# A change to a kernel

A Trainium2 kernel in raw Bass. Each change is traced through the code before it is run; then its result is given, and at the end why.

## The inputs

From the reference program:

~~~python
D_MODEL = 1024
BATCH = 1
SEQ = 1024
DEPTH = 1
HEAD_DIM = 64
N_Q_HEADS = 8
N_KV_HEADS = 2
GROUP = N_Q_HEADS // N_KV_HEADS
ATTN_WIDTH = N_Q_HEADS * HEAD_DIM
KV_WIDTH = N_KV_HEADS * HEAD_DIM
WINDOW = 128
BLOCK = 128
ROPE_THETA = 10000.0
LRU_WIDTH = D_MODEL // 2
LRU_HEADS = 8
LRU_BLOCK = LRU_WIDTH // LRU_HEADS
LRU_C = 8.0
CONV_WIDTH = 4
N_EXPERTS = 32
TOP_K = 4
D_EXPERT = D_MODEL
SWIGLU_LIMIT = 7.0
SWIGLU_ALPHA = 1.702
MOE_CHUNK = 128
NORM_EPS = 1e-6
NEG_INF = -1e30
IN_SPLITS = (ATTN_WIDTH, KV_WIDTH, KV_WIDTH, LRU_WIDTH, LRU_WIDTH, D_MODEL, D_MODEL)
IN_WIDTH = sum(IN_SPLITS)
kernel_name = "hybrid_swa_sink_rglru_moe_block"
_drawn_inputs = setup_inputs
def setup_inputs(seed: int = 0) -> dict:
    key = jax.random.key(seed)
    ks = jax.random.split(key, 24)
    f32 = jnp.float32
    nrm = lambda k, shape, scale: jax.random.normal(k, shape, f32) * scale
    a0 = jax.random.uniform(ks[9], (DEPTH, LRU_WIDTH), f32, 0.9, 0.999)
    s0 = a0 ** (1.0 / LRU_C)
    lru_lambda = jnp.log(s0) - jnp.log1p(-s0)
    return {
        "x": nrm(ks[0], (BATCH, SEQ, D_MODEL), 1.0),
        "positions": jnp.broadcast_to(jnp.arange(SEQ, dtype=jnp.int32), (BATCH, SEQ)),
        "norm_mix_g": 1.0 + nrm(ks[1], (DEPTH, D_MODEL), 0.02),
        "w_in": nrm(ks[2], (DEPTH, D_MODEL, IN_WIDTH), D_MODEL ** -0.5),
        "conv_w": nrm(ks[3], (DEPTH, CONV_WIDTH, LRU_WIDTH), CONV_WIDTH ** -0.5),
        "conv_b": nrm(ks[4], (DEPTH, LRU_WIDTH), 0.01),
        "w_rg": nrm(ks[5], (DEPTH, LRU_HEADS, LRU_BLOCK, LRU_BLOCK), LRU_BLOCK ** -0.5),
        "b_rg": nrm(ks[6], (DEPTH, LRU_WIDTH), 0.01),
        "w_ig": nrm(ks[7], (DEPTH, LRU_HEADS, LRU_BLOCK, LRU_BLOCK), LRU_BLOCK ** -0.5),
        "b_ig": nrm(ks[8], (DEPTH, LRU_WIDTH), 0.01),
        "lru_lambda": lru_lambda,
        "attn_sinks": nrm(ks[10], (DEPTH, N_Q_HEADS), 0.5),
        "w_attn_o": nrm(ks[11], (DEPTH, ATTN_WIDTH, D_MODEL), ATTN_WIDTH ** -0.5),
        "w_lru_o": nrm(ks[12], (DEPTH, LRU_WIDTH, D_MODEL), LRU_WIDTH ** -0.5),
        "w_out": nrm(ks[13], (DEPTH, D_MODEL, D_MODEL), D_MODEL ** -0.5),
        "norm_ffn_g": 1.0 + nrm(ks[14], (DEPTH, D_MODEL), 0.02),
        "w_router": nrm(ks[15], (DEPTH, D_MODEL, N_EXPERTS), D_MODEL ** -0.5),
        "b_router": nrm(ks[16], (DEPTH, N_EXPERTS), 0.01),
        "w_gate_up": nrm(ks[17], (DEPTH, N_EXPERTS, D_MODEL, 2 * D_EXPERT), D_MODEL ** -0.5),
        "b_gate_up": nrm(ks[18], (DEPTH, N_EXPERTS, 2 * D_EXPERT), 0.01),
        "w_down": nrm(ks[19], (DEPTH, N_EXPERTS, D_EXPERT, D_MODEL), D_EXPERT ** -0.5),
        "b_down": nrm(ks[20], (DEPTH, N_EXPERTS, D_MODEL), 0.01),
        "norm_final_g": 1.0 + nrm(ks[21], (D_MODEL,), 0.02),
    }
def setup_inputs(seed=0):
    import zlib
    import numpy as np
    out = dict(_drawn_inputs(seed))
    spreads = {}
    factors = {'b_rg': 22.093,
     'b_ig': 7.015,
     'attn_sinks': 8.0,
     'b_gate_up': 8.0,
     'b_down': 8.0,
     'norm_final_g': 7.556}
    for name, (base, spread) in spreads.items():
        noise = np.random.default_rng([zlib.crc32(name.encode()), seed]).standard_normal(out[name].shape)
        drawn = base * np.exp(spread * noise) if base else spread * noise
        out[name] = __import__('jax').numpy.asarray(drawn.astype(out[name].dtype))
    for name, factor in factors.items():
        out[name] = (out[name] * factor).astype(out[name].dtype)
    return out
~~~

## The kernel

This version passes the check below. Parts that the changes do not touch are left out, as marked.

~~~python
import concourse.bass as bass
from concourse import mybir
from contextlib import ExitStack
import math
SEQ, D = 1024, 1024
P = 128
NT = SEQ // P
KD = D // P
HALF = 512
N_Q, N_KV, HD = 8, 2, 64
GROUP = N_Q // N_KV
QW, KVW, LW = N_Q * HD, N_KV * HD, D // 2
LM = LW // P
CONV = 4
NE, TOPK = 32, 4
MAXS = 2 * NE
NJ = MAXS + 2
NU = 6
SLOTS = 8
TAIL = 32
QUART = P // TAIL
QC = D // QUART
UNIT = KD * HALF
SHIFT = 4
# ... lines 25 to 31 stand in the diff
PER_GATE = (3, 3, 3, 3, 0, 0, 0, 0)
BRANCH = [("x", m, th) for th in range(2) for m in range(LM)]
for q, m in enumerate((0, 2)):
    BRANCH += [("y", q, 0)] + [(g, m_, th) for m_ in (m, m + 1) for g in ("r", "i") for th in range(2)]
BRANCH += [("y", m, 0) for m in (2, 3)] + [("y", m, 1) for m in range(LM)]
IN_ORDER = ("x", "y", "kv", "q")
FAR = 4096
NEG_INF = -1e30
LRU_C = 8.0
LIMIT, ALPHA = 7.0, 1.702
GLU_LIMIT = LIMIT / (1.0 + math.exp(-LIMIT * ALPHA))
EPS = 1e-6
A_COLS = 6528
TWO_PI_PARTS = (6.28125, 0.00193500518798828125, 3.0199159819562e-07)
MAGIC = 12582912.0
def hybrid_decoder_block(nc, x, positions, norm_mix_g, w_in, conv_w, conv_b, w_rg, b_rg, w_ig, b_ig,
                         lru_lambda, attn_sinks, w_attn_o, w_lru_o, w_out, norm_ffn_g, w_router, b_router,
                         w_gate_up, b_gate_up, w_down, b_down, norm_final_g, inv_freq, out):
    f32, bf16, i32, u32 = mybir.dt.float32, mybir.dt.bfloat16, mybir.dt.int32, mybir.dt.uint32
    ALU, ACT = mybir.AluOpType, mybir.ActivationFunctionType
    AX = mybir.AxisListType.X
    ds = bass.ds
# ... lines 54 to 68 left out
    with ctx:
# ... lines 70 to 81 left out
        ring = sb("ring", [P, SLOTS * UNIT])
# ... lines 83 to 90 left out
        w_hi = over("w_hi", [P, NBUF, 2 * HALF], at_ring, 2 * UNIT)
        w_lo = over("w_lo", [P, NBUF, 2 * HALF], at_ring, 3 * UNIT)
# ... lines 93 to 127 left out
        bias3 = region_s[:, 0:1536].bitcast(bf16)
# ... lines 129 to 150 left out
        sgate = [[take(HALF) for _ in range(2)] for _ in range(2)]
# ... lines 152 to 156 left out
        o_hi, o_lo = pieces("o_hi", OBUF, HALF), pieces("o_lo", OBUF, HALF)
        ow_hi = pieces("ow_hi", 2 * GROUP, P)
        bstage = half_slot(4, 2)[:, 0:3 * D]
# ... lines 160 to 171 left out
        gsig = [take(HALF) for _ in range(2)]
        act_rows = [take(HALF) for _ in range(2)]
        glu = [take(HALF) for _ in range(2)]
# ... lines 175 to 225 left out
        psum = ctx.enter_context(nc.psum_tensor("psum", [P, 8 * HALF], f32))
        def bank(n, count=1):
            return psum[:, n * HALF:(n + count) * HALF]
# ... lines 229 to 247 left out
        gate_mm, sgate_done, merged_done = (sem(n) for n in ("gate_mm", "sgate_done", "merged_done"))
# ... lines 249 to 252 left out
        bias_in, bias_done, filled = sem("bias_in"), sem("bias_done"), sem("filled")
# ... lines 254 to 266 left out
        hi_done, lo_done, sub_mm, rows_lo_done, act_lo_done = (
            sem(n) for n in ("hi_done", "lo_done", "sub_mm", "rows_lo_done", "act_lo_done"))
# ... lines 269 to 289 left out
        def _(sp):
# ... lines 291 to 332 left out
            sp.dma_start(wo_sb[0], w_out_v[:, :, 0:HALF]).then_inc(wo_in[0], 16)
            sp.wait_ge(gate_mm, KD * KD)
            sp.dma_start(wo_sb[1], w_out_v[:, :, HALF:D]).then_inc(wo_in[1], 16)
            sp.wait_ge(o_mm, 16 * KD)
            def unit(i, e):
                col = (0, D, HALF, D + HALF, 0, HALF)[i]
                src = wgu_v if i < 4 else wdn_v
                s_ = src[:, e, :, col:col + HALF] if isinstance(e, int) else (
                    src[:, ds(e, 1), :, col:col + HALF].rearrange("p a k n -> p (a k) n"))
# ... lines 342 to 381 left out
        def _(pe):
# ... lines 383 to 396 left out
            def branch(n):
                kind, m, th = BRANCH[n]
                if n >= 4:
                    pe.wait_ge(branch_out, n - 3)
                cols, toks = slice(m * P, (m + 1) * P), slice(th * HALF, (th + 1) * HALF)
                if kind in ("r", "i"):
                    if kind == "r" and th == 0:
# ... lines 404 to 407 left out
                if kind == "x" and m == 0:
                    pe.wait_ge(hT_lo_done, 4 * (th + 1))
                for k in range(KD):
                    if m == 0 and th == 0:
                        pe.wait_ge(in_lo_done, IN_ORDER.index(kind) * KD + k + 1)
                    last = three(bank(4 + n % 4), hi[:, k, cols], lo[:, k, cols], hT_hi[:, k, toks], hT_lo[:, k, toks],
# ... lines 414 to 424 left out
            def project_kv(b, ks):
# ... lines 426 to 428 left out
                toks = slice(b * P, (b + 1) * P)
# ... lines 430 to 436 left out
            def project_q(b, ks):
                if b >= 1 and ks[0] == 0:
                    pe.wait_ge(rope_q_done, b)
                toks = slice(b * P, (b + 1) * P)
# ... lines 441 to 458 left out
            def scores(b):
# ... lines 460 to 465 left out
                for h in range(GROUP):
                    for at_, width, slot_ in keys:
                        for g in range(N_KV):
                            rows = slice(64 * g, 64 * g + 64)
                            c = h * 2 * P + at_ * P
                            last = mm(bank(2 + 2 * g, 2)[:, c:c + width * P], qT[rows, h, :],
                                      kT[rows, slot_ * P:(slot_ + width) * P], start=True, stop=True)
# ... lines 473 to 483 left out
            def values(b):
                pe.wait_ge(pT_done, 2 * b + 2)
                pe.wait_ge(v_done, b + 1)
                if b < NT - 2:
                    pe.wait_ge(score_read, 2 * (b + 1) + 1)
                else:
                    pe.wait_ge(rope_q_done, NT)
                if b == NT - 1:
                    pe.wait_ge(oT_done, NT - 1)
                for kb in range(2):
                    for g in range(N_KV):
                        last = mm(value_bank(b)[64 * g:64 * g + 64, :], vrow[:, (b + kb) % 4, 64 * g:64 * g + 64],
                                  pT[g][:, kb * HALF:(kb + 1) * HALF], start=(kb == 0), stop=(kb == 1))
                last.then_inc(pv_mm, 1)
            def gate_bank(th, q):
                return bank(2 + 2 * th + q)
            def out_bank(th, q):
                return bank((6 + 2 * th + q) % 8)
            def gate_piece(n):
                j, k = n // KD, n % KD
                first, final = k == 0, k == KD - 1
                hi, lo = g_hi[n % 2], g_lo[j % 2][:, k, :]
                if n == 0:
# ... lines 507 to 512 stand in the diff
                    for th in range(2):
                        mm(gate_bank(th, q), hi[:, cols], hT_lo[:, k, th * HALF:(th + 1) * HALF], start=False, stop=False)
                    for th in range(2):
                        last = mm(gate_bank(th, q), lo[:, cols], hT_hi[:, k, th * HALF:(th + 1) * HALF], start=False, stop=final)
                last.then_inc(gate_mm, 1)
            project_kv(0, range(KD))
            project_q(0, range(KD))
            for s in range(1, NT):
                project_q(s, range(0, 4))
                turn_qk(s - 1)
                project_q(s, range(4, 6))
                if s >= 2:
                    turn_prob(s - 2, 0)
                project_q(s, range(6, KD))
                scores(s - 1)
                project_kv(s, range(0, 4))
                if s >= 2:
                    turn_prob(s - 2, 1)
                project_kv(s, range(4, KD))
                if s >= 2:
                    values(s - 2)
# ... lines 534 to 544 left out
            gate_piece(4)
            values(NT - 1)
            for n in range(5, KD):
                gate_piece(n)
            pe.wait_ge(oT_done, NT)
            pe.wait_ge(lru_done, LM)
            def out_pieces(j, lo_, hi_):
                for p_ in range(16 * j + lo_, 16 * j + hi_):
                    r, th = p_ // 2, p_ % 2
                    k, q = r // 2 % GROUP, r % 2
                    if p_ == 0:
                        pe.wait_ge(pT_done, 2 * NT)
                    if p_ == 16 * j and j >= 1:
                        pe.wait_ge(merged_done, 2 * j)
                    pe.wait_ge(o_lo_done, p_ + 1)
                    lo = (wao_lo, wlo_lo)[q][:, k, j * P:(j + 1) * P]
                    three(out_bank(th, q), ow_hi[r % 8], lo, o_hi[p_ % OBUF], o_lo[p_ % OBUF],
                          k == 0, k == GROUP - 1).then_inc(o_mm, 1)
            for j in range(KD):
                if j == KD - 1:
                    out_pieces(j, 0, 16)
                    break
# ... lines 567 to 574 stand in the diff
            pe.wait_ge(merged_done, 2 * KD)
            def router_T(t):
                pe.wait_ge(h2_done, t + 1)
                if t >= 1:
                    pe.wait_ge(h2T_done, 2 * t - 1)
                for k in range(KD):
                    last = tr(bank(4, 2)[:, k * P:(k + 1) * P], h2[t % 2][:, k * P:(k + 1) * P], ident[:])
                last.then_inc(h2T_mm, 1)
            def router_mm(t):
                pe.wait_ge(h2T_done, 2 * t + 1)
                if t >= 1:
                    pe.wait_ge(logit_done, t)
                for k in range(KD):
                    q = k % QUART
                    last = mm(bank(6)[NE * q:NE * (q + 1), 0:P], wrt[:, k, :], h2T[:, k * P:(k + 1) * P],
                              start=(k < QUART), stop=(k >= QUART))
                last.then_inc(logit_mm, 1)
            def router_sum(t):
                pe.wait_ge(h2T_done, 2 * t + 2)
                mm(bank(6)[:, P:P + NE], part, eq[:], start=True, stop=True).then_inc(logit_mm, 1)
            def rank(t):
                pe.wait_ge(mask_done, t + 1)
# ... lines 597 to 602 left out
            for t in range(NT + 3):
                if t < NT:
# ... lines 605 to 607 left out
                    for half in range(2):
                        if half == 1 and t >= 2:
                            router_mm(t - 2)
                        for k in range(KD):
# ... lines 612 to 614 left out
                            right = slice(k * HALF, (k + 1) * HALF)
# ... lines 616 to 631 left out
                        mm(bank(5)[:, 0:2], first_hot[:, s, :], first_row[:, s, :], start=(s == 0), stop=False)
            for s in range(NT):
                last = mm(bank(1)[:, 0:NE], ones_b[:], mask_b[:, s, :], start=(s == 0), stop=(s == NT - 1))
            last.then_inc(count_mm, 1)
            pe.wait_ge(first_built, 2)
            for s in range(NT - 2, NT):
                last = mm(bank(5)[:, 0:2], first_hot[:, s, :], first_row[:, s, :], start=False, stop=(s == NT - 1))
            last.then_inc(count_mm, 1)
            def rows_turn():
                for k in range(KD):
                    last = tr(bank(6, 2)[:, k * P:(k + 1) * P], rows_g[:, k * P:(k + 1) * P], ident[:])
                last.then_inc(rowsT_mm, 1)
            pe.sem_inc(sub_mm, NBUF)
            pe.sem_inc(tgate_mm)
            pe.sem_inc(tup_mm)
            pe.sem_inc(tdown_mm)
            pe.wait_ge(slot_done, NT)
            pe.wait_ge(rows_in, 16)
            rows_turn()
            pe.wait_ge(columns_done, 1)
            for q in range(4):
                last = tr(bank(0)[0:1, q * P:(q + 1) * P], tab_c[:, q:q + 1], ident[:])
# ... lines 654 to 660 stand in the diff
                    _, _, tail, before, more, _, _ = load_step(pe, j)
                    def bias(dst, i, c, width, rows):
                        return mm(dst, sel_cur[0:96, 0:rows], bias3[0:96, BIAS_COL[i] + c:BIAS_COL[i] + c + width],
                                  start=False, stop=True)
                    def piece(n):
                        i, k0 = sub_unit(n)
                        buf = n % NBUF
                        hi, lo = (rows_hi, rows_lo) if i < 4 else (act_hi, act_lo)
                        pe.wait_ge(hi_done, j * SUBS + n + 1)
                        for q in range(2):
                            ks = slice((k0 + q) * P, (k0 + q + 1) * P)
                            wh = w_hi[:, buf, q * HALF:(q + 1) * HALF]
                            mm(bank(i), hi[:, ks], wh, start=(k0 + q == 0), stop=False)
                            mm(bank(i), lo[:, ks], wh, start=False, stop=False)
                        pe.wait_ge(lo_done, j * SUBS + n + 1)
                        for q in range(2):
                            last = mm(bank(i), hi[:, (k0 + q) * P:(k0 + q + 1) * P], w_lo[:, buf, q * HALF:(q + 1) * HALF],
                                      start=False, stop=False)
                        last.then_inc(sub_mm, 1)
                        if k0 + 2 == KD:
                            if i == 0:
                                pe.wait_ge(sel_ready, j + 1)
                            bias(bank(i), i, 0, HALF, P).then_inc(unit_mm[i], 1)
# ... lines 684 to 692 left out
                    for n in range(SUBS):
                        if n in ACT_T:
                            half = ACT_T.index(n)
# ... lines 696 to 734 left out
        def _(act):
# ... lines 736 to 743 left out
            def hT_high(t):
                act.wait_ge(xT_done, t + 1)
                act.activation(hT_hi[:, :, t * P:(t + 1) * P], bank(2 * (t % 2), 2).rearrange("p (k n) -> p k n", k=KD),
                               ACT.Copy).then_inc(hT_hi_done, 1)
            def in_high(dst, src, arrived):
                act.wait_ge(arrived, 16)
                for k in range(KD):
                    act.activation(dst[:, k, :], src[:, k, :], ACT.Copy, scale=gmix[:, k:k + 1]).then_inc(in_hi_done, 1)
            def branch_copy(n):
                kind, m, th = BRANCH[n]
                act.wait_ge(branch_mm, n + 1)
                if kind in ("r", "i"):
                    dst = xr[:, m, 3 + th * HALF:3 + (th + 1) * HALF] if kind == "r" else igate[:, m, th * HALF:(th + 1) * HALF]
                    act.activation(dst, bank(4 + n % 4), ACT.Sigmoid, bias=(brg if kind == "r" else big)[:, m:m + 1]).then_inc(branch_out, 1)
                else:
                    dst = xr[:, m, 3 + th * HALF:3 + (th + 1) * HALF] if kind == "x" else lruT[:, m, th * HALF:(th + 1) * HALF]
                    act.activation(dst, bank(4 + n % 4), ACT.Copy).then_inc(branch_out, 1)
# ... lines 761 to 806 left out
            def gate_high(n):
# ... lines 808 to 812 left out
                act.activation(g_hi[n % 2], g_sb[j % 2][:, k, :], ACT.Copy, scale=gmix[:, k:k + 1]).then_inc(gate_hi, 1)
            def qkT_out(b):
# ... lines 815 to 817 left out
                act.activation(qT, bank(6), ACT.Copy).then_inc(qkT_done, 1)
                act.activation(kT[:, (b + 1) % 4 * P:((b + 1) % 4 + 1) * P], bank(7)[:, 0:P], ACT.Copy).then_inc(qkT_done, 1)
            def pT_out(b, g):
# ... lines 821 to 823 left out
                act.activation(pT[g], bank(6, 2), ACT.Copy).then_inc(pT_done, 1)
# ... lines 825 to 832 left out
            def oT_out(b):
# ... lines 834 to 836 left out
                act.activation(oT[:, :, b * P:(b + 1) * P], value_bank(b).rearrange("p (h q) -> p h q", h=GROUP),
                               ACT.Copy).then_inc(oT_done, 1)
# ... lines 839 to 857 left out
            gate_high(5)
            pT_out(NT - 1, 1)
            oT_out(NT - 1)
            def weight_high(r):
                j, k, q = r // 8, r // 2 % 4, r % 2
                if r < 2:
                    act.wait_ge((wao_in, wlo_in)[q], (32, 16)[q])
                if r >= 8:
                    act.wait_ge(o_mm, 2 * (r - 8) + 2)
                act.activation(ow_hi[r % 8], (wao_sb, wlo_sb)[q][:, k, j * P:(j + 1) * P], ACT.Copy).then_inc(ow_hi_done, 1)
            def out_high(p_):
                r, th = p_ // 2, p_ % 2
                k, q = r // 2 % 4, r % 2
                if p_ == 0:
                    act.wait_ge(oT_done, NT)
                if p_ >= OBUF:
                    act.wait_ge(o_mm, p_ - OBUF + 1)
                act.activation(o_hi[p_ % OBUF], (oT, lruT)[q][:, k, th * HALF:(th + 1) * HALF], ACT.Copy).then_inc(o_hi_done, 1)
            def sigmoids(j):
                act.wait_ge(gate_mm, KD * (j + 1))
                if j >= 1:
                    act.wait_ge(merged_done, 2 * j)
# ... lines 880 to 885 stand in the diff
            for r in range(1, 8):
                weight_high(r)
            for p_ in range(OBUF):
                out_high(p_)
            for j in range(KD):
                last = j == KD - 1
# ... lines 892 to 898 stand in the diff
                    break
                gate_high((j + 1) * KD + 1)
                for p_ in range(4, 7):
                    out_high(16 * j + p_)
                weight_high(8 * (j + 1))
                weight_high(8 * (j + 1) + 1)
                for k in range(2, KD):
                    gate_high((j + 1) * KD + k)
                    if k < 5:
                        for p_ in range(3 * k + 1, 3 * k + 4):
                            out_high(16 * j + p_)
                    weight_high(8 * (j + 1) + k)
                for p_ in range(OBUF):
                    out_high(16 * (j + 1) + p_)
            def h2T_out(t):
                act.wait_ge(h2T_mm, t + 1)
                if t >= 1:
                    act.wait_ge(logit_mm, 2 * t - 1)
                act.activation(h2T, bank(4, 2), ACT.Copy).then_inc(h2T_done, 1)
            def part_out(t):
                act.wait_ge(logit_mm, 2 * t + 1)
                act.activation(part, bank(6)[:, 0:P], ACT.Copy).then_inc(h2T_done, 1)
            def wo_high(q):
# ... lines 922 to 925 left out
                cols = slice((q % 4) * D, (q % 4 + 1) * D)
                act.activation(wo_hi[half][:, cols], wo_sb[half].rearrange("p k n -> p (k n)")[:, cols],
                               ACT.Copy).then_inc(wo_hi_done, 1)
            def merged_high(t):
# ... lines 930 to 933 left out
                act.activation(m_hi[t % 2][:], merged[:, :, t * P:(t + 1) * P], ACT.Copy).then_inc(m_hi_done, 1)
# ... lines 935 to 939 left out
            merged_high(0)
            for q in range(2, 8):
                wo_high(q)
            merged_high(1)
            for t in range(NT):
                if t >= 2:
                    part_out(t - 2)
                act.wait_ge(x2_done, t + 1)
                if t >= 2:
                    act.wait_ge(h2T_mm, t - 1)
                    act.wait_ge(h2_out[t % 2], 16 * (t // 2))
                act.activation(h2[t % 2], xb[t % 2], ACT.Square, accum_out=ssq[:, 1, t:t + 1]).then_inc(ssq_done, 1)
                act.wait_ge(ssq_done, NT + t + 1)
                act.activation(rms[:, 1, t:t + 1], ssq[:, 1, t:t + 1], ACT.Sqrt, bias=eps[:], scale=1.0 / D).then_inc(rms_done, 1)
                if t + 2 < NT:
                    merged_high(t + 2)
                if t >= 1:
                    h2T_out(t - 1)
                if t >= 3:
                    gate_exp(t - 3)
            part_out(NT - 2)
            h2T_out(NT - 1)
# ... lines 962 to 967 stand in the diff
                i, k0 = sub_unit(n)
                if k0 == 0:
                    wait_reg(act, w_arrived[i], j * 16 + 16)
                act.wait_ge(sub_mm, j * SUBS + n + 1)
                act.activation(w_hi[:, n % NBUF, :], place[i][:, k0 * HALF:(k0 + 2) * HALF], ACT.Copy).then_inc(hi_done, 1)
            act.sem_inc(y_done)
            act.sem_inc(ty_done)
            act.activation(ssq[:, 2, 0:1], eps, ACT.Sigmoid)
            for n in range(NBUF):
                high(n, 0)
            act.wait_ge(rowsT_mm, 1)
            rowsT_out()
            act.wait_ge(table_done, 1)
            total = act.value_load(ends[0:1, 0:1], min_val=1, max_val=MAXS)
            with act.Fori(0, MAXS // 2) as pair:
                for u in range(2):
                    j = pair * 2 + u
                    with act.If(j < total):
                        _, _, tail, before, more, _, _ = load_step(act, j)
                        def sigmoid(half):
                            act.wait_ge(unit_mm[2 * half], j + 1)
                            act.activation(gsig[half], bank(2 * half), ACT.Sigmoid, scale=ALPHA).then_inc(gsig_done, 1)
                        def actT_out(half):
                            act.wait_ge(actT_mm, j * 2 + half + 1)
                            act.activation(act_hi[:, half * HALF:(half + 1) * HALF], bank(2 * half), ACT.Copy).then_inc(actT_done, 1)
                        def output(half):
                            act.wait_ge(unit_mm[4 + half], j + 1)
                            act.activation(yrow[u][:, half * HALF:(half + 1) * HALF], bank(4 + half), ACT.Copy,
                                           scale=meta[:, u, 1:2].bitcast(f32)).then_inc(y_done, 1)
                        for n in range(NBUF, SUBS):
                            high(n, j)
                            if n == 8:
                                sigmoid(0)
                            if n == 13:
# ... lines 1002 to 1007 stand in the diff
                                    act.activation(rowsT_tail, bank(7)[:, 0:KD * TAIL], ACT.Copy).then_inc(trowsT_done, 1)
                            if n == 19:
# ... lines 1010 to 1017 stand in the diff
                        with act.If(more > 0):
                            wait_reg(act, rowsT_mm, j + 2)
                            rowsT_out()
                            high(0, j + 1)
                        wait_reg(act, added, j * 16 + 16)
                        output(0)
                        with act.If(more > 0):
                            high(1, j + 1)
                            high(2, j + 1)
                        output(1)
                        with act.If(more > 0):
                            high(3, j + 1)
                        with act.If(tail > 0):
                            wait_reg(act, tdown_mm, before + 2)
                            wait_reg(act, tadded, before * 16 + 16)
                            act.activation(yrow_t, bank(3)[:, QC:2 * QC], ACT.Copy,
                                           scale=meta_t[:, u, 1:2].bitcast(f32)).then_inc(ty_done, 1)
                        act.nop()
            for t in range(NT):
                act.wait_ge(rows_tile_in[t], 32)
                act.activation(fjunk, fin[t], ACT.Square, accum_out=ssq[:, 2, t:t + 1]).then_inc(ssq_done, 1)
# ... lines 1039 to 1041 left out
        def _(pool):
            g = nc.gpsimd
            steps = [0]
            def then(ins):
                steps[0] += 1
                ins.then_inc(pool_step, 1)
                pool.wait_ge(pool_step, steps[0])
# ... lines 1049 to 1094 left out
            for q in range(3):
                g.dma_start(bstage[32 * q:32 * q + 32, 0:2 * D], b_gate_up[0]).then_inc(bias_in, 16)
                g.dma_start(bstage[32 * q:32 * q + 32, 2 * D:3 * D], b_down[0]).then_inc(bias_in, 16)
# ... lines 1098 to 1150 left out
            for half in (slice(0, HALF), slice(HALF, 3 * QC), slice(3 * QC, D)):
# ... lines 1152 to 1193 left out
        def _(dve):
            v = nc.vector
            steps = [0]
            def then(ins):
                steps[0] += 1
                ins.then_inc(dve_step, 1)
                dve.wait_ge(dve_step, steps[0])
# ... lines 1201 to 1207 left out
            def hT_low(t):
                dve.wait_ge(hT_hi_done, t + 1)
                v.tensor_tensor(out=hT_lo[:, :, t * P:(t + 1) * P], in0=bank(2 * (t % 2), 2).rearrange("p (k n) -> p k n", k=KD),
                                in1=hT_hi[:, :, t * P:(t + 1) * P].bitcast(f32), op=ALU.subtract).then_inc(hT_lo_done, 1)
            in_at = [0]
            def in_low(dst, src, hi):
                for k in range(KD):
                    in_at[0] += 1
                    dve.wait_ge(in_hi_done, in_at[0])
                    v.scalar_tensor_tensor(out=dst[:, k, :], in0=src[:, k, :], scalar=gmix[:, k:k + 1], in1=hi[:, k, :].bitcast(f32),
                                           op0=ALU.mult, op1=ALU.subtract).then_inc(in_lo_done, 1)
# ... lines 1219 to 1262 left out
            for dst, quarter in ((sin, 0.0), (cos, 0.25)):
                then(v.tensor_scalar(turn, ang, 1.0 / (2 * 3.141592653589793), quarter, ALU.mult, ALU.add))
                then(v.tensor_scalar(turn, turn, MAGIC, None, ALU.add))
                then(v.tensor_scalar(turn, turn, MAGIC, None, ALU.subtract))
# ... lines 1267 to 1297 left out
            def rope(b, heads, mm_done, rope_done):
# ... lines 1299 to 1308 left out
                then(v.tensor_tensor(out=qk[:, heads, 0:32], in0=pa, in1=pb, op=ALU.subtract))
# ... lines 1310 to 1312 left out
            def rope_q(b):
                rope(b, slice(0, N_Q), q_mm, rope_q_done)
            def rope_kv(b):
                rope(b, slice(N_Q, N_Q + N_KV), kv_mm, rope_k_done)
# ... lines 1317 to 1324 left out
            def score_max(b, g):
                hs = slice(GROUP * g, GROUP * (g + 1))
# ... lines 1327 to 1331 left out
            def normalise(b, g):
                hs = slice(GROUP * g, GROUP * (g + 1))
# ... lines 1334 to 1338 left out
            def gate_low(n):
                j, k = n // KD, n % KD
                dve.wait_ge(gate_hi, n + 1)
                v.scalar_tensor_tensor(out=g_lo[j % 2][:, k, :], in0=g_sb[j % 2][:, k, :], scalar=gmix[:, k:k + 1],
                                       in1=g_hi[n % 2].bitcast(f32), op0=ALU.mult, op1=ALU.subtract).then_inc(gate_lo, 1)
            def wo_low(q):
                half, cols = q // 4, slice((q % 4) * D, (q % 4 + 1) * D)
                dve.wait_ge(wo_hi_done, q + 1)
                v.tensor_tensor(out=wo_lo[half][:, cols], in0=wo_sb[half].rearrange("p k n -> p (k n)")[:, cols],
                                in1=wo_hi[half][:, cols].bitcast(f32), op=ALU.subtract).then_inc(wo_lo_done, 1)
            def weight_low(r):
                j, k, q = r // 8, r // 2 % 4, r % 2
                cols = slice(j * P, (j + 1) * P)
                dve.wait_ge(ow_hi_done, r + 1)
                v.tensor_tensor(out=(wao_lo, wlo_lo)[q][:, k, cols], in0=(wao_sb, wlo_sb)[q][:, k, cols],
                                in1=ow_hi[r % 8].bitcast(f32), op=ALU.subtract)
            def out_low(p_):
                r, th = p_ // 2, p_ % 2
                k, q = r // 2 % 4, r % 2
                dve.wait_ge(o_hi_done, p_ + 1)
                v.tensor_tensor(out=o_lo[p_ % OBUF], in0=(oT, lruT)[q][:, k, th * HALF:(th + 1) * HALF],
                                in1=o_hi[p_ % OBUF].bitcast(f32), op=ALU.subtract).then_inc(o_lo_done, 1)
            def bias_part(j):
                if j == 0:
# ... lines 1363 to 1378 stand in the diff
            lru_out(1)
            for s in range(1, NT + 1):
                b = s - 1
                if s < NT:
                    rope_q(s)
                score_scale(b, 0)
                score_scale(b, 1)
                if s == NT:
                    gate_low(0)
                    gate_low(1)
                score_max(b, 0)
                if s < NT:
                    rope_kv(s)
                score_max(b, 1)
                if s == NT:
                    gate_low(2)
                normalise(b, 0)
                if s == 1:
                    lru_out(2)
                    lru_out(3)
                normalise(b, 1)
            for n in range(3, 6):
                gate_low(n)
            def merge(j, th):
                dve.wait_ge(o_mm, 16 * j + 12 + th + 1)
                dve.wait_ge(sgate_done, 4 * j + 4)
                mg = merged[:, j, th * HALF:(th + 1) * HALF]
                v.tensor_tensor(out=mg, in0=sgate[th][0], in1=bank((6 + 2 * th) % 8), op=ALU.mult)
                dve.wait_ge(o_mm, 16 * j + 14 + th + 1)
                then(v.tensor_tensor(out=sgate[th][1], in0=sgate[th][1], in1=bank((7 + 2 * th) % 8), op=ALU.mult))
                v.tensor_tensor(out=mg, in0=mg, in1=sgate[th][1], op=ALU.add).then_inc(merged_done, 1)
# ... lines 1410 to 1446 left out
            def top(t):
# ... lines 1448 to 1451 left out
                v.tensor_tensor(out=gate4[:, t, :], in0=top_v[:, t, 0:TOPK], in1=bc(top_v[:, t, 0:1], [P, TOPK]),
                                op=ALU.subtract).then_inc(gexp_in, 1)
# ... lines 1454 to 1473 left out
            def first_rows(lo, hi):
                ts = slice(lo, hi)
                n = hi - lo
                v.tensor_reduce(out=first_at[:, ts], in_=slot_f[:, ts, :], axis=AX, op=ALU.min)
                then(v.scalar_tensor_tensor(out=first_w[:, ts, :], in0=slot_f[:, ts, :], scalar=float(SEQ),
                                            in1=entry[:, ts, :, 1].bitcast(f32), op0=ALU.is_lt, op1=ALU.mult))
                v.tensor_reduce(out=first_row[:, ts, 1:2], in_=first_w[:, ts, :], axis=AX, op=ALU.add)
                v.tensor_tensor(out=first_hot[:, ts, :], in0=bc(iota_s[:, None, :], [P, n, P]),
                                in1=bc(first_at[:, ts, None], [P, n, P]), op=ALU.is_equal).then_inc(first_built, 1)
            def merged_low(t):
                dve.wait_ge(m_hi_done, t + 1)
                v.tensor_tensor(out=m_lo[:, :, t * P:(t + 1) * P], in0=merged[:, :, t * P:(t + 1) * P],
                                in1=m_hi[t % 2][:].bitcast(f32), op=ALU.subtract).then_inc(m_lo_done, 1)
            merged_low(0)
            for q in range(2, 8):
                wo_low(q)
            merged_low(1)
            dve.wait_ge(gffn_in, 16)
            for t in range(NT):
                dve.wait_ge(wo_mm, t + 1)
                dve.wait_ge(xb_in[t % 2], 16 * (t // 2 + 1))
                v.tensor_tensor(out=xb[t % 2], in0=bank(2 * (t % 2), 2), in1=xb[t % 2], op=ALU.add).then_inc(x2_done, 1)
                dve.wait_ge(rms_done, NT + t + 1)
                v.reciprocal(rinv[:, 1, t:t + 1], rms[:, 1, t:t + 1]).then_inc(rinv_done, 1)
                dve.wait_ge(rinv_done, NT + t + 1)
                v.scalar_tensor_tensor(out=h2[t % 2], in0=xb[t % 2], scalar=rinv[:, 1, t:t + 1], in1=gffn,
# ... lines 1500 to 1511 stand in the diff
            first_rows(0, NT - 2)
            top(NT - 1)
            place_rows(NT - 2)
            place_rows(NT - 1)
            dve.wait_ge(slot_done, NT)
            first_rows(NT - 2, NT)
            dve.wait_ge(count_mm, 2)
            v.tensor_scalar(meta[:, 0, 0:1], bank(5)[:, 0:1], float(FAR), None, ALU.add)
            v.tensor_copy(meta[:, 0, 1:2].bitcast(f32), bank(5)[:, 1:2]).then_inc(first_meta, 1)
            dve.wait_ge(count_mm, 1)
            then(v.tensor_copy(cnt, bank(1)[:, 0:NE]))
            then(v.memset(nch, 1.0))
            for q in range(1, SEQ // P):
                then(v.scalar_tensor_tensor(out=nch, in0=cnt, scalar=float(P * q + TAIL), in1=nch, op0=ALU.is_gt, op1=ALU.add))
            then(v.memset(cexc, 0.0))
            then(v.tensor_tensor_scan(cinc, nch, cexc, 0.0, ALU.add, ALU.add))
            then(v.tensor_tensor(out=cexc, in0=cinc, in1=nch, op=ALU.subtract))
            p_ = bc(iota_p, [P, NE])
            then(v.tensor_tensor(out=ended, in0=cinc, in1=p_, op=ALU.is_le))
            then(v.tensor_reduce(out=tab_c[:, 0:1], in_=ended, axis=AX, op=ALU.add))
            then(v.tensor_scalar(tab_c[:, 0:1], tab_c[:, 0:1], float(NE - 1), None, ALU.min))
# ... lines 1533 to 1535 left out
            then(v.tensor_tensor(out=tab_c[:, 1:2], in0=iota_p, in1=tab_c[:, 1:2], op=ALU.subtract))
            then(v.tensor_scalar(tab_c[:, 1:2], tab_c[:, 1:2], float(NT - 1), None, ALU.min))
            then(v.tensor_tensor(out=begun, in0=begun, in1=ended, op=ALU.subtract))
# ... lines 1539 to 1545 left out
            then(v.tensor_tensor(out=tab_c[:, 3:4], in0=cinc[:, NE - 1:NE], in1=iota_p, op=ALU.subtract))
# ... lines 1547 to 1550 left out
            later, now = slice(1, NJ), slice(0, MAXS + 1)
            then(v.memset(zero, 0.0))
            then(v.tensor_tensor_scan(upto, short, zero, 0.0, ALU.add, ALU.add))
            then(v.tensor_tensor(out=upto, in0=upto, in1=short, op=ALU.subtract))
# ... lines 1555 to 1566 left out
            def low(n, j):
                i, k0 = sub_unit(n)
                dve.wait_ge(hi_done, j * SUBS + n + 1)
                v.tensor_tensor(out=w_lo[:, n % NBUF, :], in0=place[i][:, k0 * HALF:(k0 + 2) * HALF],
                                in1=w_hi[:, n % NBUF, :].bitcast(f32), op=ALU.subtract).then_inc(lo_done, 1)
            def rows_low():
                v.tensor_tensor(out=rows_lo[:], in0=bank(6, 2), in1=rows_hi[:].bitcast(f32),
                                op=ALU.subtract).then_inc(rows_lo_done, 1)
# ... lines 1575 to 1579 left out
            with dve.Fori(0, MAXS // 2) as pair:
                for u in range(2):
                    j = pair * 2 + u
                    with dve.If(j < total):
# ... lines 1584 to 1594 left out
                            wait_reg(dve, tgsig_done, before + 1)
                            v.tensor_tensor(out=tail_glu, in0=bank(1)[:, 0:QC], in1=tail_sig, op=ALU.mult).then_inc(tglu_step, 1)
                            wait_reg(dve, tup_mm, before + 2)
                            v.tensor_scalar(tail_act, bank(0)[:, 0:QC], LIMIT + 1.0, 1.0 - LIMIT, ALU.min, ALU.max).then_inc(tglu_step, 1)
                            wait_reg(dve, tglu_step, before * 2 + 2)
                            v.scalar_tensor_tensor(out=tail_act, in0=tail_glu, scalar=GLU_LIMIT, in1=tail_act,
                                                   op0=ALU.min, op1=ALU.mult).then_inc(tact_done, 1)
                        def actT_low(half):
                            dve.wait_ge(actT_done, j * 2 + half + 1)
                            v.tensor_tensor(out=act_lo[:, half * HALF:(half + 1) * HALF], in0=bank(2 * half),
                                            in1=act_hi[:, half * HALF:(half + 1) * HALF].bitcast(f32),
                                            op=ALU.subtract).then_inc(act_lo_done, 1)
                        for n in range(NBUF, SUBS):
                            low(n, j)
                            if n == 9:
                                gate_part(0)
                            if n == 11:
                                up_part(0)
                            if n == 13:
                                gate_part(1)
                            if n == 16:
                                actT_low(0)
# ... lines 1617 to 1626 stand in the diff
                            for n in range(NBUF):
                                low(n, j + 1)
                            wait_reg(dve, unit_mm[5], j + 1)
                            wait_reg(dve, tdown_mm, before + tail + 1)
                            selector(e_next)
                        dve.nop()
            for t in range(NT):
                dve.wait_ge(rms_done, 2 * NT + t + 1)
                v.reciprocal(rinv[:, 2, t:t + 1], rms[:, 2, t:t + 1]).then_inc(rinv_done, 1)
                dve.wait_ge(rinv_done, 2 * NT + t + 1)
                v.scalar_tensor_tensor(out=fin[t], in0=fin[t], scalar=rinv[:, 2, t:t + 1], in1=gfin,
                                       op0=ALU.mult, op1=ALU.mult).then_inc(fin_done, 1)
_INS = ["x", "positions", "norm_mix_g", "w_in", "conv_w", "conv_b", "w_rg", "b_rg", "w_ig", "b_ig", "lru_lambda",
        "attn_sinks", "w_attn_o", "w_lru_o", "w_out", "norm_ffn_g", "w_router", "b_router", "w_gate_up", "b_gate_up",
        "w_down", "b_down", "norm_final_g"]
def kernel(**inputs):
    import numpy as _np
    import concourse.bacc as _bacc
    from concourse import mybir as _mybir
    from concourse.bass_utils import run_bass_kernel_spmd as _run
    nc = _bacc.Bacc("TRN2", target_bir_lowering=False, num_devices=1)
    arrays, args = {}, []
# ... lines 1649 to 1661 left out
~~~

## The check

Each version is built for the chip and then run in the instruction-level simulator with its race detector on. The run must end, and the outputs must be finite and agree with the reference within bounds. A version can fail by a data race, a semaphore race, a deadlock, NaN or inf, wrong values, a read of memory that it has not written, or a refusal by the build. The simulator fills memory that was never written with NaN and refuses most reads of bytes that still belong to an earlier tile.

## Change 1, to the kernel above

~~~diff
--- before.py
+++ after.py
@@ -25,7 +25,7 @@
 SUBS = 24
 NBUF = 4
 TAIL_ROWS_AT, TAIL_GU_AT, TAIL_ACT_AT, NEXT_ROWS_AT = 13, 16, 21, 20
-ACT_T = (12, 18)
+ACT_T = (12, 17)
 FILL = 16
 OBUF = 3
 LEAD = 4
@@ -507,6 +507,8 @@
                     pe.wait_ge(score_read, 2 * NT)
                 pe.wait_ge(gate_lo, n + 1)
                 for q in range(2):
+                    if j >= 1 and k == 0:
+                        pe.wait_ge(sgate_done, 4 * j - 2 + 2 * q)
                     cols = slice(q * P, (q + 1) * P)
                     for th in range(2):
                         mm(gate_bank(th, q), hi[:, cols], hT_hi[:, k, th * HALF:(th + 1) * HALF], start=first, stop=False)
@@ -567,8 +569,6 @@
                 out_pieces(j, 0, LEAD)
                 done = LEAD
                 for k in range(KD):
-                    if k == 0:
-                        pe.wait_ge(sgate_done, 4 * (j + 1))
                     gate_piece((j + 1) * KD + k)
                     out_pieces(j, done, done + PER_GATE[k])
                     done += PER_GATE[k]
@@ -654,7 +654,7 @@
             last.then_inc(columns_mm, 1)
             pe.wait_ge(table_done, 1)
             total = pe.value_load(ends[0:1, 0:1], min_val=1, max_val=MAXS)
-            pe.wait_ge(bias_done, 1)
+            pe.wait_ge(bias_done, 3)
             BIAS_COL = (0, D, HALF, D + HALF, 2 * D, 2 * D + HALF)
             with pe.Fori(0, MAXS) as j:
                 with pe.If(j < total):
@@ -880,6 +880,8 @@
                 for q in range(2):
                     for th in range(2):
                         act.activation(sgate[th][q], bank(2 + 2 * th + q), ACT.Sigmoid).then_inc(sgate_done, 1)
+                        if q == 0 and th == 0:
+                            out_high(16 * j + 3)
             gate_high(6)
             weight_high(0)
             gate_high(7)
@@ -892,7 +894,6 @@
                 if not last:
                     gate_high((j + 1) * KD)
                 sigmoids(j)
-                out_high(16 * j + 3)
                 if last:
                     for p_ in range(4, 16):
                         out_high(16 * j + p_)
@@ -962,6 +963,9 @@
             part_out(NT - 1)
             for t in range(NT - 3, NT):
                 gate_exp(t)
+            act.wait_ge(bias_done, 2)
+            act.activation(bias3[64:96, :], bstage[64:96, :], ACT.Copy).then_inc(bias_done, 1)
+            act.wait_ge(bias_done, 3)
             def rowsT_out():
                 act.activation(rows_hi[:], bank(6, 2), ACT.Copy).then_inc(rowsT_done, 1)
             def high(n, j):
@@ -1002,6 +1006,8 @@
                                 sigmoid(1)
                             if n == 16:
                                 actT_out(0)
+                            if n == 19:
+                                actT_out(1)
                             if n == 17:
                                 with act.If(tail > 0):
                                     wait_reg(act, trowsT_mm, before + 1)
@@ -1010,8 +1016,6 @@
                                 with act.If(tail > 0):
                                     wait_reg(act, tgate_mm, before + 2)
                                     act.activation(tail_sig, bank(1)[:, 0:QC], ACT.Sigmoid, scale=ALPHA).then_inc(tgsig_done, 1)
-                            if n == 20:
-                                actT_out(1)
                         with act.If(tail > 0):
                             wait_reg(act, tactT_mm, before + 1)
                             act.activation(actT_tail, bank(3)[:, 0:2 * P], ACT.Copy).then_inc(tactT_done, 1)
@@ -1363,16 +1367,16 @@
                     dve.wait_ge(bias_in, 96)
                     then(v.tensor_scalar(bstage[0:96, D:2 * D], bstage[0:96, D:2 * D], 1.0, None, ALU.add))
                     then(v.tensor_copy(bias3[0:96, :], bstage[0:96, :]))
-                if j == 1:
-                    then(v.tensor_tensor(out=bstage[0:96, :], in0=bstage[0:96, :], in1=bias3[0:96, :], op=ALU.subtract))
-                if j == 2:
-                    v.tensor_copy(bias3[32:64, :], bstage[32:64, :])
-                    then(v.tensor_copy(bias3[64:96, :], bstage[64:96, :]))
-                if j == 3:
-                    then(v.tensor_tensor(out=bstage[64:96, :], in0=bstage[64:96, :], in1=bias3[64:96, :], op=ALU.subtract))
-                if j == 4:
-                    v.tensor_copy(bias3[64:96, :], bstage[64:96, :]).then_inc(bias_done, 1)
-                    dve.wait_ge(bias_done, 1)
+                if j in (1, 2):
+                    cols = slice(3 * HALF * (j - 1), 3 * HALF * j)
+                    then(v.tensor_tensor(out=bstage[0:96, cols], in0=bstage[0:96, cols], in1=bias3[0:96, cols], op=ALU.subtract))
+                if j in (3, 4):
+                    rows = slice(32 * (j - 2), 32 * (j - 1))
+                    then(v.tensor_copy(bias3[rows, :], bstage[rows, :]))
+                if j in (5, 6):
+                    cols = slice(3 * HALF * (j - 5), 3 * HALF * (j - 4))
+                    v.tensor_tensor(out=bstage[64:96, cols], in0=bstage[64:96, cols], in1=bias3[64:96, cols],
+                                    op=ALU.subtract).then_inc(bias_done, 1)
             rope_kv(0)
             rope_q(0)
             lru_out(0)
@@ -1500,12 +1504,12 @@
                                        op0=ALU.mult, op1=ALU.mult).then_inc(h2_done, 1)
                 if t + 2 < NT:
                     merged_low(t + 2)
-                if 1 <= t <= 5:
-                    bias_part(t - 1)
                 if t >= 2:
                     top(t - 2)
                 if t >= 3:
                     place_rows(t - 3)
+                if t >= 1:
+                    bias_part(t - 1)
             top(NT - 2)
             place_rows(NT - 3)
             v.tensor_scalar(first_row[:, :, 0], iota_t[:], iota_p, float(-FAR), ALU.add, ALU.add)
@@ -1617,10 +1621,9 @@
                             if n == 17:
                                 up_part(1)
                             if n == 19:
+                                actT_low(1)
                                 with dve.If(tail > 0):
                                     tail_glu_part()
-                            if n == 20:
-                                actT_low(1)
                         with dve.If(more > 0):
                             dve.wait_ge(rowsT_done, j + 2)
                             rows_low()
~~~

### Trace

1. Inventory, in diff order.
- `ACT_T` goes from (12, 18) to (12, 17): the PE transpose of activation half 1 into bank 2 comes one piece earlier.
- `gate_piece` gains per-q waits on `sgate_done`. The whole wait `4 * (j + 1)` in the j loop goes.
- PE waits `bias_done` for 3 instead of 1.
- `sigmoids(j)` issues `out_high(16*j+3)` after its first sigmoid. The later call goes.
- ACT gains waits on `bias_done` (2, then 3) and an activation from `bstage[64:96]` to `bias3[64:96]`.
- ACT `actT_out(1)` moves from n=20 to n=19, ahead of the tail sigmoid.
- DVE `bias_part` is recut into j=0..6 and placed after `top`/`place_rows`, for t=1..7.
- DVE `actT_low(1)` moves from n=20 to n=19, before `tail_glu_part`.

2. Gate banks. `gate_bank(th,q)` is 2+2th+q, so q=0 uses banks 2 and 4 and q=1 uses banks 3 and 5. ACT reads them in the order q=0 (th 0, 1), then q=1 (th 0, 1). For j=1 the waits are 2 and 4. Value 2 means banks 2 and 4 of j=0 are read; value 4 adds 3 and 5. For j=4 they are 14 and 16, with 12 increments from j=0..2 and four more from j=3. For j=7 they are 26 and 28. While q=0 of the new gate writes banks 2 and 4, ACT may still read 3 or 5, which are other banks. The Trainium skill's PSUM page makes the collision unit bank × quadrant, so this is clean. Only ACT increments `sgate_done`, from a strict FIFO, so an intermediate value is unambiguous. The removed wait is covered by the q=1 wait before any write to 3 or 5.

3. Can `out_high` between the sigmoids block its own supplier? For p=16j+3 it waits `o_mm >= 16j+1`. At j=0 this is PE's piece 0, issued by `out_pieces(0, 0, LEAD)` before `gate_piece(8)`, so before any `sgate_done` wait. Piece 0 needs `o_lo_done` 1, from DVE's `out_low(0)`, which waits for ACT's `out_high(0)`, issued ahead of the j loop. At j=3 piece 48 needs `merged_done` 6, which `sigmoids(3)` has itself just waited for, and `out_high(48..50)` ended iteration 2. At j=7 piece 112 needs `merged_done` 14, from merges of j=6 that need `sgate_done` 28, already reached. The DVE loop calling these helpers is left out. The printed `merge(j)` wants `o_mm` 16j+13, which lies past the piece in question, so its wait on `sgate_done` 4j+4 cannot come first. Out pieces write banks 6, 7, 0 and 1, disjoint from the sigmoid banks. No cycle appears.

4. The sgate overwrite still has `merged_done >= 2j` in front of all four sigmoids. The o_hi slot for p=16j+3 is freed by the wait on piece 16j, as before. Order of `o_hi_done` increments is unchanged: ..., 16j+2, 16j+3, 16j+4.

5. Bias arithmetic. With b in `bstage` and three copies in row groups 0, 32 and 64: j=0 gives bias3 = bf16(b). j=1 covers columns 0:1536 and j=2 covers 1536:3072, which together are 3D = 3072, so `bstage` becomes b-hi. j=3 gives rows 32:64 and j=4 gives rows 64:96, both mid. j=5 and j=6 subtract mid from rows 64:96 in the two column halves, with `cols` from 3*HALF*(j-5). ACT then writes the low part into rows 64:96. These are the same three parts as before. t=1..7 gives j=0..6, so every part runs, once.

6. Ordering within those parts. Could j=5 read a stale j=4 copy? `then(...)` waits for completion, and so does each of j=0..4. j=5 and j=6 touch different columns, so no wait is needed between them. Each increments `bias_done`, giving 1 and 2. ACT waits 2, which needs both, and then reads `bstage[64:96]` and overwrites `bias3[64:96]` that both had read. ACT adds the third, and PE waits 3. No different set of increments can meet 2 or 3. The new ACT operands start at partition 64, span 32 partitions and sit in SBUF, with an fp32 source and a bf16 destination. All are legal, and the ScalarE page computes in fp32 with Copy.

7. Who may overwrite `bstage` during its longer life? It is `half_slot(4, 2)`, whose definition is left out. If half slots are 2048 words, index 4 is the start of ring slot 2, which is `w_hi` at `2 * UNIT`; 3072 words stay inside that slot. The first writer of `w_hi` is ACT `high(0, 0)`, after `act.wait_ge(bias_done, 3)`. That wait covers ACT's own read and both DVE subtracts. If the numbering were whole slots, the overwriter would be an SP unit load whose guard lies in lines 342-381, left out. A guard of `bias_done >= 1` there would now be too early. No printed line shows one, so this stays a residual risk.

8. Liveness of the bias waits. DVE reaches j=6 at t=7, after `top(5)` and `place_rows(4)`. Those depend on PE and ACT work of earlier tiles, plus `gate_exp` in the ACT loop, none of which needs `bias_done`. ACT waits for 2 only after `gate_exp(7)`, which already needs DVE's later `top(NT-1)`. PE waits for 3 at its expert loop, past all router products. No cycle.

9. Expert loop, half 1, j=0. PE at n=17 needs the half 1 activation, made by DVE `up_part(1)` after `low(17)`. `low(17)` needs `high(17)`, which waits `sub_mm >= 18`. With the seed of 4 that is 14 real pieces, 0 to 13. `up_part(1)` also needs unit 3 finished. Four pieces per unit in unit order puts that at piece 15, before n=17; `sub_unit` itself is not printed. Bank 2 is free by then, since `gate_part(1)` at n=13 reads it ahead of `up_part(1)` in DVE order.

10. ACT n=19: `high(19)` needs pieces through 15, then `actT_out(1)` waits `actT_mm` 2, supplied by PE at n=17. DVE n=19: `low(19)`, then `actT_low(1)` waits `actT_done` 2. If PE stands before piece 18 for the half 1 low part, nothing in this chain asks for piece 17 or 18. `actT_done` order stays half 0 (n=16), then half 1 (n=19).

11. Tail branch with tail=1. ACT n=17 needs PE's row turn at 13, then frees PE's gate/up at 16, ahead of the transpose at 17. ACT n=19 issues `actT_out(1)`, then the sigmoid needing `tgate_mm`. DVE does `actT_low(1)`, then the tail glu needing `tgsig_done`. PE's `TAIL_ACT_AT` is 21, later. All waits point backward. Tail gate and up use banks 1 and 0, half 1 uses bank 2. For a later step j=5 the counters are `actT_mm` 12 and `sub_mm` 120+n+1, with the same distances.

12. Weighing. No printed line gives a fault. The riskiest new access is ACT's late read of `bstage[64:96]`; it is ordered after DVE by `act.wait_ge(bias_done, 2)` and before the reuse as `w_hi` by `act.wait_ge(bias_done, 3)`. Should the forecast miss, the likeliest cause is a race on `bstage` through an unseen guard. The version is expected to pass.

Verdict before the run: it passes the check (chance of passing: 82 in 100).

### Result

The version passed the check.

## Why change 1 passed

A near version failed with a data race:

~~~text
RaceCondition: Single-core race (core 0)
WRITE(w_hi_49) without proper synchronization with prior op READ(ring) which is Activation instruction #573, but this WRITE is only synchronized with Activation instructions through #572.
Prior Instruction I-5264 : ACT Activation wait:S[bias_done]>=2 out=[dt.bfloat16@region_s_set+524288:[[8192, 32], [1, 3072]]] in=[dt.float32@ring_set+2105344:[[32768, 32], [1, 3072]], 0, 1, 0] func=ActivationFunctionType.Copy  update:S[bias_done]++1
[cut]
~~~

From that version to this one:

~~~diff
--- before.py
+++ after.py
@@ -966,4 +966,5 @@
             act.wait_ge(bias_done, 2)
             act.activation(bias3[64:96, :], bstage[64:96, :], ACT.Copy).then_inc(bias_done, 1)
+            act.wait_ge(bias_done, 3)
             def rowsT_out():
                 act.activation(rows_hi[:], bank(6, 2), ACT.Copy).then_inc(rowsT_done, 1)
~~~

The likeliest break is ACT's late read of `bstage[64:96, :]`, because those bytes are reused as `w_hi`. The near version's message puts that read at `ring_set+2105344` with row step 32768. Subtracting 64 × 32768 = 2097152 leaves 8192 words, which is `2 * UNIT`, exactly where `w_hi` is placed. The 3072 words read overlap its first three 1024-word buffers.

`high(n, 0)` writes them on ACT. Its printed wait on `sub_mm`, first met by `pe.sem_inc(sub_mm, NBUF)`, does not cover ACT's own earlier read. PE's wait on `bias_done` holds back PE, not ACT.

The message names the prior read (the Copy waiting `bias_done>=2`) and the write `w_hi_49`. The write's instruction is cut off, so `high(0, 0)` is likely. The added `act.wait_ge(bias_done, 3)` is the only differing line, and it waits for that Copy's own increment. The only printed writer of `w_hi` is ACT's `high`, so the message implies the deciding rule: for the checker, program order on ACT alone does not count as synchronization. The Trainium skill's PSUM and TensorE pages call ScalarE's queue strict FIFO; the chip's outcome without the wait is not run.

`act.wait_ge(bias_done, 2)` covers both DVE subtractions, which read `bias3` and write `bstage`.

The trace in hindsight. Step 7 decided it, with step 6 for the DVE side. Step 7 depended on the unprinted `half_slot`; the message's offset of 8192 words confirms its first reading. Its doubt about an unseen guard too early on `bias_done` is settled for the checker by the pass. Step 3 leaned on the left-out DVE loop, step 8 on the unprinted `gate_exp`, step 9 on `sub_unit` and `gate_part`, and steps 10 and 11 on the left-out placement of PE's tail and transpose blocks; the pass shows no hang there. Recounted: `sgate_done` 14 and 16 at j=4, 26 and 28 at j=7; 14 real pieces for `sub_mm` 18; 120 and 12 at j=5.

To carry over. When a last read of a staging buffer moves to the engine that later overwrites those bytes under another name, check that this engine itself has a wait that covers the read, or an explicit drain, before the overwrite; another engine's wait alone does not serve.
